# A change to a kernel

A Trainium2 kernel in raw Bass for eight cores. Each change is traced through the code before it is run; then its result is given, and at the end why.

## The inputs

From the reference program:

~~~python
D_MODEL = 2048
BATCH = 2
SEQ = 4096
DEPTH = 1
ROPE_THETA = 500000.0
EPS = 1e-6
A_GROUPS = 8
A_GROUP_DIM = 128
A_WIDTH = A_GROUPS * A_GROUP_DIM
CHUNK = 128
B_HEADS = 8
B_KV_HEADS = 2
B_HEAD_DIM = 128
B_WIDTH = B_HEADS * B_HEAD_DIM
IDX_HEADS = 16
IDX_DIM = 64
TOPK_MAX = 256
Q_BLOCK = 128
M_HEADS = 4
M_HEAD_DIM = 256
M_WIDTH = M_HEADS * M_HEAD_DIM
MEM_LEN = 256
SPLIT_SIZES = (
    A_WIDTH, A_WIDTH, A_WIDTH,
    B_WIDTH, B_KV_HEADS * B_HEAD_DIM, B_KV_HEADS * B_HEAD_DIM,
    B_WIDTH,
    IDX_HEADS * IDX_DIM, IDX_DIM, IDX_HEADS,
    M_WIDTH, M_WIDTH,
    D_MODEL, D_MODEL, D_MODEL,
)
D_IN = sum(SPLIT_SIZES)
SPLIT_OFFSETS = tuple(int(o) for o in np.cumsum(SPLIT_SIZES)[:-1])
def setup_inputs(seed: int = 0) -> dict:
    key = jax.random.key(seed)
    ks = jax.random.split(key, 24)
    f32 = jnp.float32
    nrm = lambda k, shape, scale: jax.random.normal(k, shape, f32) * scale
    L = DEPTH
    return {
        'x': jax.random.normal(ks[0], (BATCH, SEQ, D_MODEL), f32),
        'mem': jax.random.normal(ks[1], (BATCH, MEM_LEN, D_MODEL), f32),
        'positions': jnp.arange(SEQ, dtype=jnp.int32)[None, :]
                     + jax.random.randint(ks[2], (BATCH, 1), 0, 1024, dtype=jnp.int32),
        'norm_gain': 1.0 + nrm(ks[3], (L, D_MODEL), 0.01),
        'w_in': nrm(ks[4], (L, D_MODEL, D_IN), D_MODEL ** -0.5),
        'gmlp_ln_gain': 1.0 + nrm(ks[5], (L, A_WIDTH), 0.01),
        'gmlp_ln_bias': nrm(ks[6], (L, A_WIDTH), 0.01),
        'spatial_w': nrm(ks[7], (L, A_GROUPS, CHUNK, CHUNK), CHUNK ** -0.5),
        'spatial_b': 1.0 + nrm(ks[8], (L, A_GROUPS, CHUNK), 0.1),
        'w_branch_a': nrm(ks[9], (L, A_WIDTH, D_MODEL), A_WIDTH ** -0.5),
        'q_norm_gain': 1.0 + nrm(ks[10], (L, B_HEAD_DIM), 0.01),
        'k_norm_gain': 1.0 + nrm(ks[11], (L, B_HEAD_DIM), 0.01),
        'idx_k_ln_gain': 1.0 + nrm(ks[12], (L, IDX_DIM), 0.01),
        'idx_k_ln_bias': nrm(ks[13], (L, IDX_DIM), 0.01),
        'w_branch_b': nrm(ks[14], (L, B_WIDTH, D_MODEL), B_WIDTH ** -0.5),
        'mem_norm_gain': 1.0 + nrm(ks[15], (L, D_MODEL), 0.01),
        'w_mem_kv': nrm(ks[16], (L, D_MODEL, 2 * M_WIDTH), D_MODEL ** -0.5),
        'mem_q_norm_gain': 1.0 + nrm(ks[17], (L, M_HEAD_DIM), 0.01),
        'mem_k_norm_gain': 1.0 + nrm(ks[18], (L, M_HEAD_DIM), 0.01),
        'w_branch_m': nrm(ks[19], (L, M_WIDTH, D_MODEL), M_WIDTH ** -0.5),
        'w_out': nrm(ks[20], (L, D_MODEL, D_MODEL), D_MODEL ** -0.5),
    }
~~~

## The kernel

This version passes the check below. Parts that the changes do not touch are left out, as marked.

~~~python
import numpy as np
import concourse.bass as bass
import concourse.mybir as mybir
from concourse.bass_utils import run_bass_kernel_spmd
F32 = mybir.dt.float32
BF16 = mybir.dt.bfloat16
I32 = mybir.dt.int32
AF = mybir.ActivationFunctionType
ALU = mybir.AluOpType
AX = mybir.AxisListType
D = 2048
SEQ = 4096
NB = 8
NOWN = NB * 128
# ... lines 15 to 38 left out
    def mark(self, *event):
        self.n += self.step
        self.table[event] = self.n
        return self.sem
    def at(self, *event):
        return self.sem, self.table[event] if self.counted else self.table.get(event, 1)
# ... lines 45 to 54 left out
        before, self.tenant[bank] = self.tenant[bank], drained
# ... lines 56 to 59 left out
class Mem:
# ... lines 61 to 63 left out
    def tile(self, name, free, dtype):
# ... lines 65 to 73 left out
        elif len(free) == 3:
            ap = ap.rearrange("p (a b c) -> p a b c", a=free[0], b=free[1], c=free[2])
        return ap
class Prog:
# ... lines 78 to 84 left out
        self.DVE = self.counter("dve_done")
        self.POOL = self.counter("pool_done")
# ... lines 87 to 107 left out
    def declare(self):
        def di(name, shape, dt=F32):
            return self.nc.dram_tensor(name, list(shape), dt, kind="ExternalInput").ap()
# ... lines 111 to 130 left out
        self.iq_d = self.nc.dram_tensor("iq_rows", [NB, 128, 1024], BF16, kind="Internal").ap()
        self.q_d = self.nc.dram_tensor("q_rows", [NB, 128, 1024], BF16, kind="Internal").ap()
        self.y = self.nc.dram_tensor("y", [NOWN, D], F32, kind="ExternalOutput").ap()
    def plan(self):
        m = self.m = Mem(self.nc)
        self.psum = self.nc.alloc_psum_tensor("ps", [128, 8, 512], F32)
        self.ident = m.tile("ident", [128], BF16)
# ... lines 138 to 142 left out
        self.iwf = m.tile("iwf", [NB, 16], F32)
# ... lines 144 to 190 left out
        self.diag = [m.tile(f"diag{i}", [16, 128], BF16) for i in range(2)]
        self.relu = [m.tile(f"relu{i}", [2, 512], BF16) for i in range(2)]
# ... lines 193 to 214 left out
        self.qb.append(m.tile("qb1", [8, 128], BF16))
        self.zr = [m.tile(f"zr{i}", [512], BF16) for i in range(2)]
        zr_top = m.top
        self.relu.append(m.tile("relu2", [2, 512], BF16))
# ... lines 219 to 227 left out
        self.wbuf_late.append(m.tile("wl1", [16, 512], BF16))
# ... lines 229 to 239 left out
        self.vln = m.tile("vln", [NB, 1024], BF16)
# ... lines 241 to 254 left out
        self.sg.append(m.tile("sg2", [512], F32))
# ... lines 256 to 263 left out
        self.wbuf_late.append(m.tile("wl2", [16, 512], BF16))
# ... lines 265 to 270 left out
        self.wbuf_late.append(m.tile("wl3", [16, 512], BF16))
# ... lines 272 to 284 left out
        b, before = self.banks.take(name, drained)
# ... lines 286 to 303 left out
    def dve_const(self, e):
        e.memset(self.ones, 1.0).then_inc(self.DVE.mark("const", 0), 1)
        e.wait_ge(*self.POOL.at("const", 1))
        e.tensor_copy(out=self.ident, in_=self.identf).then_inc(self.DVE.mark("const", "all"), 1)
# ... lines 308 to 341 left out
    def pe_tr(self, e, t):
        e.wait_ge(*self.DVE.at("k", "xs", t))
        for half in range(2):
# ... lines 345 to 348 left out
            for c in range(8):
                kc = half * 8 + c
                i = e.transpose(out=pb[:, c * 128:(c + 1) * 128], in_=self.xs_of(t)[:, kc * 128:(kc + 1) * 128], identity=self.ident)
# ... lines 352 to 371 left out
    def pe_ktr(self, e, g):
        b, before = self.banks.take(("k", "ktr", g), (self.DVE, "k", "kT", g))
# ... lines 374 to 377 left out
        for h in range(2):
            for tt in range(4):
                i = e.transpose(out=pb[:, h * 512 + tt * 128:h * 512 + (tt + 1) * 128], in_=self.kn[g % 2][:, tt, h * 128:(h + 1) * 128], identity=self.ident)
        i.then_inc(self.PE.mark("k", "ktr", g), 1)
        b, before = self.banks.take(("k", "itr", g), (self.ACT, "k", "ikT", g))
# ... lines 383 to 386 left out
        for tt in range(4):
            i = e.transpose(out=pb[:, tt * 128:(tt + 1) * 128], in_=self.ikd[:, tt, :], identity=self.ident)
# ... lines 389 to 405 left out
    def act_keys(self, e, t):
# ... lines 407 to 411 left out
        if self.own(t):
            e.activation(out=self.iwf[:, t // 4, :], in_=ps[:, 320:336], func=AF.Copy, scale=float(0.25 * 0.125)).then_inc(self.ACT.mark("iw", t // 4), 1)
# ... lines 414 to 453 left out
    def dve_trig(self, e):
# ... lines 455 to 459 left out
        e.tensor_tensor(out=ang, in0=self.posf.unsqueeze(2).to_broadcast([128, 32, 24]), in1=self.row(R_INV).unsqueeze(1).to_broadcast([128, 32, 24]), op=ALU.mult).then_inc(self.DVE.mark("k", "tg", 0), 1)
        e.wait_ge(*self.DVE.at("k", "tg", 0))
        for which in range(2):
# ... lines 463 to 466 left out
            e.tensor_scalar(out=ki, in0=ang, scalar1=1.0 / (2 * PI), scalar2=None, op0=ALU.mult).then_inc(self.DVE.mark("k", "tg", 2 + which), 1)
# ... lines 468 to 470 left out
            e.scalar_tensor_tensor(out=rr, in0=kf, scalar=-2 * PI, in1=ang, op0=ALU.mult, op1=ALU.add).then_inc(self.DVE.mark("k", "tg", 6 + which), 1)
            e.wait_ge(*self.DVE.at("k", "tg", 6 + which))
            e.tensor_scalar(out=rr, in0=rr, scalar1=-PI, scalar2=PI, op0=ALU.max, op1=ALU.min).then_inc(self.DVE.mark("k", "ang", which), 1)
    def dve_xs(self, e, t):
# ... lines 475 to 482 left out
        e.scalar_tensor_tensor(out=self.xs_of(t), in0=self.x[t % 4], scalar=sm[:, 2:3], in1=self.gain, op0=ALU.mult, op1=ALU.mult).then_inc(self.DVE.mark("k", "xs", t), 1)
# ... lines 484 to 499 left out
    def dve_keys(self, e, t):
# ... lines 501 to 509 left out
        for h in range(2):
            e.scalar_tensor_tensor(out=self.kn[g % 2][:, tt, h * 128:(h + 1) * 128], in0=ps[:, h * 128:(h + 1) * 128], scalar=ks[:, 6 + h:7 + h], in1=self.row(R_GK), op0=ALU.mult, op1=ALU.mult).then_inc(self.DVE.mark("k", "kn", t, h), 1)
        e.tensor_scalar(out=self.ikc[g % 2][:, tt, :], in0=ps[:, 256:320], scalar1=ks[:, 0:1], scalar2=ks[:, 5:6], op0=ALU.subtract, op1=ALU.mult).then_inc(self.DVE.mark("k", "ikn", t), 1)
# ... lines 513 to 532 left out
    def pool_rope(self, e, ev, x1, x2, cos, sin, tmp, before):
# ... lines 534 to 536 left out
        e.tensor_tensor(out=a, in0=x1, in1=cos, op=ALU.mult).then_inc(self.POOL.mark(*ev, "r", 0), 1)
        e.tensor_tensor(out=b, in0=x2, in1=sin, op=ALU.mult).then_inc(self.POOL.mark(*ev, "r", 1), 1)
        e.tensor_tensor(out=c, in0=x2, in1=cos, op=ALU.mult).then_inc(self.POOL.mark(*ev, "r", 2), 1)
        e.tensor_tensor(out=d, in0=x1, in1=sin, op=ALU.mult).then_inc(self.POOL.mark(*ev, "r", 3), 1)
        e.wait_ge(*self.POOL.at(*ev, "r", 3))
        e.tensor_tensor(out=x1, in0=a, in1=b, op=ALU.subtract).then_inc(self.POOL.mark(*ev, "r", 4), 1)
        e.tensor_tensor(out=x2, in0=c, in1=d, op=ALU.add).then_inc(self.POOL.mark(*ev), 1)
    def pool_kv(self, e):
        e.wait_ge(*self.ACT.at("k", "trig", 1))
        e.wait_ge(*self.CONST.at("all"))
        for g in range(8):
            ts = slice(4 * g, 4 * g + 4)
            ikc = self.ikc[g % 2]
            e.wait_ge(*self.DVE.at("k", "ikn", 4 * g + 3))
            e.tensor_tensor(out=ikc, in0=ikc, in1=self.row(R_GIK).unsqueeze(1).to_broadcast([128, 4, 64]), op=ALU.mult).then_inc(self.POOL.mark("k", "ikg", g), 1)
            e.wait_ge(*self.POOL.at("k", "ikg", g))
            e.tensor_tensor(out=ikc, in0=ikc, in1=self.row(R_BIK).unsqueeze(1).to_broadcast([128, 4, 64]), op=ALU.add).then_inc(self.POOL.mark("k", "ikb", g), 1)
            kn = self.kn[g % 2].rearrange("p t (h d) -> p t h d", h=2)
            cosk = self.cos24[:, ts, 0:16].unsqueeze(2).to_broadcast([128, 4, 2, 16])
            sink = self.sin24[:, ts, 0:16].unsqueeze(2).to_broadcast([128, 4, 2, 16])
            tk = [r.rearrange("p (t h d) -> p t h d", t=4, h=2) for r in self.rt]
            self.pool_rope(e, ("k", "rope", g), kn[:, :, :, 0:16], kn[:, :, :, 16:32], cosk, sink, tk, ("k", "irope", g - 1) if g >= 1 else None)
            ti = [r[:, 0:32].rearrange("p (t d) -> p t d", t=4) for r in self.rt]
            self.pool_rope(e, ("k", "irope", g), ikc[:, :, 0:8], ikc[:, :, 8:16], self.cos24[:, ts, 16:24], self.sin24[:, ts, 16:24], ti, ("k", "rope", g))
            e.wait_ge(*self.POOL.at("k", "irope", g))
            if g >= 1:
                e.wait_ge(*self.PE.at("k", "itr", g - 1))
            e.tensor_copy(out=self.ikd.rearrange("p t (y d) -> p t y d", y=2), in_=ikc.unsqueeze(2).to_broadcast([128, 4, 2, 64])).then_inc(self.POOL.mark("k", "ikd", g), 1)
            if g == 4:
                self.pool_w(e, 0, self.w_in, O_IQ, 512, None)
            if g == 5:
                self.pool_w(e, 1, self.w_in, O_IQ + 512, 512, None)
    def q_where(self, u):
        return u // 8, u % 8, slice((u % 8) * 128, (u % 8 + 1) * 128)
    def pe_q(self, e):
        for u in range(32):
            ch, i, qs = self.q_where(u)
            if i == 0:
                e.wait_ge(*self.W[ch % 2].at("w", ch))
            drained = (self.ACT, "q", "n", u) if u < 16 else (self.DVE, "q", "n", u, 3)
            self.pe_proj(e, ("q", "raw", u), drained, lambda k: self.hT[:, k, qs], lambda k: self.wbuf[ch % 2][:, k, :])
            if u == 2:
                self.pe_ktr(e, 7)
            if u >= 2:
# ... lines 581 to 587 stand in the diff
        if before:
            e.wait_ge(*before[0].at(*before[1:]))
        e.wait_ge(*self.POOL.at("q", "rope", u))
        pb = self.bank_bf(b)
        for c in range(4):
            i = e.transpose(out=pb[:, c * 128:(c + 1) * 128], in_=self.qn[u % 4][:, c * 128:(c + 1) * 128], identity=self.ident)
        i.then_inc(self.PE.mark("q", "tr", u), 1)
    def act_q(self, e):
        for u in range(34):
            if u < 32:
                ch, i, qs = self.q_where(u)
                ps = self.bank(self.banks.of(("q", "raw", u)))
                e.wait_ge(*self.PE.at("q", "raw", u))
                if u < 16:
                    if u >= 4:
                        e.wait_ge(*self.PE.at("q", "tr", u - 4))
                    e.activation(out=self.qn[u % 4], in_=ps, func=AF.Copy).then_inc(self.ACT.mark("q", "n", u), 1)
                else:
                    ss = self.qss[u % 2]
                    if u >= 18:
                        e.wait_ge(*self.DVE.at("q", "n", u - 2, 3))
                    for h in range(4):
                        if h == 0:
                            e.wait_ge(*(self.ACT.at("q", "sq", u - 1, 3) if u > 16 else self.ACT.at("k", "ksq", 31, 1)))
                        else:
                            e.wait_ge(*self.ACT.at("q", "sq", u, h - 1))
                        e.activation(out=self.qsq, in_=ps[:, h * 128:(h + 1) * 128], func=AF.Square, scale=float(128 ** -0.5), accum_out=ss[:, h:h + 1]).then_inc(self.ACT.mark("q", "sq", u, h), 1)
                    e.wait_ge(*self.ACT.at("q", "sq", u, 3))
                    e.activation(out=ss[:, 4:8], in_=ss[:, 0:4], func=AF.Sqrt, bias=self.col(C_EPS), scale=1.0).then_inc(self.ACT.mark("q", "sd", u), 1)
            if u == 2:
                self.act_ikT(e, 7)
            if u == 4:
                self.act_sq(e, 32)
                self.act_sd(e, 32)
            if u in (6, 9):
                self.act_hT(e, 32 if u == 6 else 33)
# ... lines 624 to 631 stand in the diff
        pb = self.bank_bf(self.banks.of(("q", "tr", u)))
        e.wait_ge(*self.SPILL[u % 4].at(u - 4))
        e.activation(out=self.qst[u % 4], in_=pb[:, 0:512].rearrange("p (c t) -> p c t", c=4), func=AF.Copy).then_inc(self.ACT.mark("q", "T", u), 1)
    def dve_q(self, e):
        e.tensor_scalar(out=self.gqs, in0=self.row(R_GQ), scalar1=float(128 ** -0.5), scalar2=None, op0=ALU.mult).then_inc(self.DVE.mark("gqs"), 1)
        for u in range(2, 34):
            if u == 2:
                self.dve_kT(e, 7)
            if 16 <= u < 32:
                ps = self.bank(self.banks.of(("q", "raw", u)))
                ss = self.qss[u % 2]
                e.wait_ge(*self.ACT.at("q", "sd", u))
                e.reciprocal(out=ss[:, 8:12], in_=ss[:, 4:8]).then_inc(self.DVE.mark("q", "rs", u), 1)
                e.wait_ge(*self.DVE.at("q", "rs", u))
                e.wait_ge(*self.PE.at("q", "tr", u - 4))
                if u == 16:
                    e.wait_ge(*self.DVE.at("gqs"))
                for h in range(4):
                    e.scalar_tensor_tensor(out=self.qn[u % 4][:, h * 128:(h + 1) * 128], in0=ps[:, h * 128:(h + 1) * 128], scalar=ss[:, 8 + h:9 + h], in1=self.gqs, op0=ALU.mult, op1=ALU.mult).then_inc(self.DVE.mark("q", "n", u, h), 1)
            if u in (4, 7):
                self.dve_xs(e, 32 if u == 4 else 33)
            if u in (6, 9):
                self.dve_hT(e, 32 if u == 6 else 33)
            if u < 18:
                e.wait_ge(*self.PE.at("q", "tr", u - 2))
                if u >= 6:
                    e.wait_ge(*self.SPILL[(u - 2) % 4].at(u - 6))
                pb = self.bank_bf(self.banks.of(("q", "tr", u - 2)))
                e.tensor_copy(out=self.qst[(u - 2) % 4], in_=pb[:, 0:512].rearrange("p (c t) -> p c t", c=4)).then_inc(self.DVE.mark("q", "T", u - 2), 1)
    def sp_q(self, e):
        for u in range(32):
            ch, i, qs = self.q_where(u)
            e.wait_ge(*(self.DVE if u < 16 else self.ACT).at("q", "T", u))
            dst = (self.iq_d if u < 16 else self.q_d)[i, :, ch % 2 * 512:ch % 2 * 512 + 512]
            e.dma_start(out=dst, in_=self.qst[u % 4].rearrange("p c t -> p (c t)")).then_inc(self.SPILL[u % 4].mark(u), 16)
        for u in range(28, 32):
            e.wait_ge(*self.SPILL[u % 4].at(u))
    def pool_q(self, e):
        e.dma_start(out=self.cmnegb, in_=self.cmneg_d).then_inc(self.CM.mark("all"), 16)
        for u in range(32):
            ch, i, qs = self.q_where(u)
            if u in (2, 3):
                self.pool_fill_w(e, u - 2)
            if u in (8, 16):
                self.pool_w(e, ch + 1, self.w_in, O_BQ + (ch - 1) * 512, 512, ("q", "raw", u - 1))
            if u < 16:
                e.wait_ge(*self.ACT.at("q", "n", u))
                nh, hd, f0 = 8, 8, 16
            else:
                e.wait_ge(*self.DVE.at("q", "n", u, 3))
                nh, hd, f0 = 4, 16, 0
            qn = self.qn[u % 4].rearrange("p (h d) -> p h d", h=nh)
            cos = self.cos24[:, 4 * i, f0:f0 + hd].unsqueeze(1).to_broadcast([128, nh, hd])
# ... lines 685 to 690 stand in the diff
        return [(kvh, kt) for kvh in range(2) for kt in range(4 * (i + 1))]
    def idx_back(self, i, n, back):
        n -= back
        while n < 0 and i > 0:
            i -= 1
            n += 8 * (i + 1)
        return (i, n) if n >= 0 else None
    def att_back(self, i, n, back):
        n -= back
        while n < 0 and i > 0:
# ... lines 701 to 711 stand in the diff
        ticks = [("prod0", i, 0)]
        f, done = 0, []
        for n, (c, p) in enumerate(self.idx_steps(i)):
# ... lines 715 to 722 stand in the diff
                ticks.append(masks.pop(0))
            ticks += done
            done = []
            while f * steps < (n + 1 - first) * nu * 16:
                ticks += self.fill_ticks(u0 + f // 16, f % 16)
                if f % 16 == 15:
                    done = [ticks.pop()]
                f += 1
        return ticks + [("S", i, i)] + done
    def fill_ticks(self, u, k):
        ticks = [("fill", u, k)]
        if k == 15:
            if self.fill_load(u) != self.fill_load(u + 1) and self.fill_load(u) + 2 < 16:
                ticks.append(("wf", self.fill_load(u) + 2, 0))
            ticks.append(("filled", u, 0))
        return ticks
    def att_ticks(self, i):
        nt = 4 * (i + 1)
        ticks = [("logit0", i, 0)]
        for n in range(2 * nt):
            ticks.append(("att", i, n))
            if n == nt + 1:
# ... lines 745 to 752 stand in the diff
                u1 = u0 + 2 if i == NB - 2 else u0 + nu
                masks = self.mask_ticks(i)
                for f in range(32):
                    if f % 8 == 0 and masks:
                        order.append(masks.pop(0))
                    order += self.fill_ticks(u1 - 2 + f // 16, f % 16)
            order += self.att_ticks(i)
            if i == NB - 2:
                for f in range(32, 16 * (nu - 2)):
                    order += self.fill_ticks(u0 + f // 16, f % 16)
        return order
    def fill_where(self, u):
        if u < 16:
            return 0, u % 8, slice(u // 8 * 512, (u // 8 + 1) * 512)
        n = u % 16
        return u // 16, n // 2, slice((n % 2) * 512, (n % 2 + 1) * 512)
    def fill_load(self, u):
        return u // 2 if u < 16 else 8 + (u - 16) // 4
    def fill_last(self, q):
        return 2 * q + 1 if q < 8 else 16 + 4 * (q - 8) + 3
    def pool_fill_w(self, e, q):
        if q >= 2:
            e.wait_ge(*self.PE.at("fill", self.fill_last(q - 2)))
        else:
            e.wait_ge(*self.DVE.at("k", "xs", 31))
        col0 = O_BZ + q % 4 * 256 if q < 8 else O_AU + (q - 8) * 256 if q < 12 else O_AZ + (q - 12) * 256
        src = self.w_in.rearrange("(c p) n -> p c n", p=128)[:, :, col0:col0 + 256]
        e.dma_start(out=self.wf[q % 2], in_=src).then_inc(self.WF[q % 2].mark(q), 16)
    def pe_fill(self, e, u, k):
        kind, c, hs = self.fill_where(u)
        if k == 0:
            q = self.fill_load(u)
            if u == 0 or self.fill_load(u - 1) != q:
                e.wait_ge(*self.WF[q % 2].at(q))
            b, before = self.banks.take(("fill", u), (self.ACT, "filled", u), (5, 7)[u % 2])
            if before:
                e.wait_ge(*before[0].at(*before[1:]))
        wc = c % 2 * 128
        i = e.matmul(self.bank(self.banks.of(("fill", u))), lhsT=self.wf[self.fill_load(u) % 2][:, k, wc:wc + 128], rhs=self.hT[:, k, hs], start=(k == 0), stop=(k == 15))
        if k == 15:
            i.then_inc(self.PE.mark("fill", u), 1)
    def act_fill(self, e, u):
        kind, c, hs = self.fill_where(u)
        e.wait_ge(*self.PE.at("fill", u))
        if kind == 2 and u >= 34:
            e.wait_ge(*self.POOL.at("gated", u - 2))
        out = (self.BT[:, c, hs], self.AT[:, c, hs], self.zr[u % 2])[kind]
        e.activation(out=out, in_=self.bank(self.banks.of(("fill", u))), func=AF.Gelu if kind == 1 else AF.Silu).then_inc(self.ACT.mark("filled", u), 1)
    def pool_fill(self, e, u):
        kind, c, hs = self.fill_where(u)
        if kind == 2:
            e.wait_ge(*self.ACT.at("filled", u))
            e.tensor_tensor(out=self.AT[:, c, hs], in0=self.AT[:, c, hs], in1=self.zr[u % 2], op=ALU.mult).then_inc(self.POOL.mark("gated", u), 1)
    def sp_dsa(self, e):
        for i in range(NB + 2):
            if i < NB:
                if i >= 2:
                    e.wait_ge(*self.PE.at("masked", i - 2))
                e.dma_start(out=self.iqb[i % 2], in_=self.iq_d[i].rearrange("p (c t) -> p c t", c=8)).then_inc(self.IQ[i % 2].mark(i), 16)
            q = i if i < 2 else i - 2
            if i < 2 or q >= 2:
                if q >= 2:
                    e.wait_ge(*self.PE.at("sum", q - 2, 8 * (q - 1) - 1))
                e.dma_start(out=self.qb[q % 2], in_=self.q_d[q].rearrange("p (c t) -> p c t", c=8)).then_inc(self.Q[q % 2].mark(q), 16)
    def pe_prod(self, e, i, n):
        c, p = self.idx_steps(i)[n]
        b0 = n % 2 * 2
        for sub in range(2):
            b, before = self.banks.take(("prod", i, n, sub), (self.ACT, "relu", i, n), b0 + sub)
            if before:
                e.wait_ge(*before[0].at(*before[1:]))
        for sub in range(2):
            half = slice(sub * 64, (sub + 1) * 64)
            m = e.matmul(self.bank(b0 + sub), lhsT=self.iqb[i % 2][half, p, :], rhs=self.ikT[half, c * 512:(c + 1) * 512], start=True, stop=True)
        m.then_inc(self.PE.mark("prod", i, n), 1)
    def pe_idx(self, e, i, n):
        steps = self.idx_steps(i)
        c, p = steps[n]
        last = c == i
        if p == 0:
            b, before = self.banks.take(("score", i, c), (self.ACT, "S", i, c), (4, 6)[c % 2])
# ... lines 834 to 842 stand in the diff
        if p == 7 and last:
            e.wait_ge(*self.CM.at("all"))
            e.matmul(b, lhsT=self.ident, rhs=self.cmnegb, start=False, stop=True).then_inc(self.PE.mark("masked", i), 1)
    def act_relu(self, e, i, n):
        e.wait_ge(*self.PE.at("prod", i, n))
        back = self.idx_back(i, n, 3)
        if back:
            e.wait_ge(*self.PE.at("wsum", *back))
        b0 = n % 2 * 2
        e.activation(out=self.relu_of(i, n), in_=self.psum[:, b0:b0 + 2, :], func=AF.Relu).then_inc(self.ACT.mark("relu", i, n), 1)
    def relu_of(self, i, n):
        return self.relu[(4 * i * (i + 1) + n) % 3]
    def act_score(self, e, i, c):
        if i >= 2:
# ... lines 857 to 872 stand in the diff
            e.wait_ge(*DVE.at("lm", i))
            e.tensor_tensor(out=self.lmin, in0=self.lmin, in1=Sv, op=ALU.add).then_inc(DVE.mark("lm2", i), 1)
            e.wait_ge(*DVE.at("lm2", i))
            e.tensor_reduce(out=lo0, in_=self.lmin, axis=AX.X, op=ALU.min).then_inc(DVE.mark("lo", i), 1)
        else:
            e.tensor_reduce(out=self.gmax, in_=Sv.rearrange("p (j g) -> p g j", g=TOPK), axis=AX.X, op=ALU.max).then_inc(DVE.mark("gmax", i), 1)
            e.wait_ge(*DVE.at("gmax", i))
            e.tensor_reduce(out=hi0, in_=self.gmax, axis=AX.X, op=ALU.max).then_inc(DVE.mark("hi", i), 1)
            e.tensor_reduce(out=lo0, in_=self.gmax, axis=AX.X, op=ALU.min).then_inc(DVE.mark("lo", i), 1)
        e.wait_ge(*DVE.at("lo", i))
        e.tensor_tensor(out=tmp, in0=lo0, in1=lo0, op=ALU.mult).then_inc(DVE.mark("b1", i), 1)
        e.wait_ge(*DVE.at("b1", i))
        e.scalar_tensor_tensor(out=tmp, in0=hi0, scalar=hi0, in1=tmp, op0=ALU.mult, op1=ALU.add).then_inc(DVE.mark("b2", i), 1)
        e.wait_ge(*DVE.at("b2", i))
        e.tensor_scalar(out=tmp, in0=tmp, scalar1=1.0, scalar2=-1.0e-4, op0=ALU.add, op1=ALU.mult).then_inc(DVE.mark("b3", i), 1)
        e.wait_ge(*DVE.at("b3", i))
        e.tensor_tensor(out=lo0, in0=lo0, in1=tmp, op=ALU.add).then_inc(DVE.mark("b4", i), 1)
        e.wait_ge(*DVE.at("b4", i))
        e.tensor_tensor(out=tmp, in0=hi0, in1=lo0, op=ALU.subtract).then_inc(DVE.mark("b5", i), 1)
        e.wait_ge(*DVE.at("b5", i))
        e.tensor_scalar(out=tmp, in0=tmp, scalar1=1.0e-6, scalar2=None, op0=ALU.add).then_inc(DVE.mark("b6", i), 1)
        e.wait_ge(*DVE.at("b6", i))
        e.tensor_scalar(out=self.wtab, in0=self.pow2, scalar1=tmp, scalar2=None, op0=ALU.mult).then_inc(DVE.mark("b7", i), 1)
        e.wait_ge(*DVE.at("b7", i))
        e.tensor_tensor(out=mid, in0=lo0, in1=self.wtab[:, 0:1], op=ALU.add).then_inc(DVE.mark("mid", i, -1), 1)
        for k in range(NIT):
            e.wait_ge(*DVE.at("mid", i, k - 1))
            e.tensor_scalar(out=self.junkb[:, 0:nk], in0=Sv, scalar1=mid, scalar2=0.0, op0=ALU.is_ge, op1=ALU.add, accum_out=cnt).then_inc(DVE.mark("cnt", i, k), 1)
            e.wait_ge(*DVE.at("cnt", i, k))
            e.tensor_scalar(out=tmp, in0=cnt, scalar1=TOPK - 0.5, scalar2=self.wtab[:, k:k + 1], op0=ALU.is_ge, op1=ALU.mult).then_inc(DVE.mark("up", i, k), 1)
            e.wait_ge(*DVE.at("up", i, k))
            e.scalar_tensor_tensor(out=mid, in0=tmp, scalar=self.wtab[:, k + 1:k + 2], in1=mid, op0=ALU.subtract, op1=ALU.add).then_inc(DVE.mark("mid", i, k), 1)
        e.wait_ge(*DVE.at("mid", i, NIT - 1))
        e.tensor_tensor(out=thr, in0=mid, in1=self.wtab[:, NIT:NIT + 1], op=ALU.subtract).then_inc(DVE.mark("thr", i), 1)
        e.wait_ge(*DVE.at("thr", i))
        nt = 4 * (i + 1)
        n8s = [min(8, nt - c8 * 8) for c8 in range((nt + 7) // 8)]
        for c8 in range(len(n8s) + 1):
            if c8 < len(n8s):
# ... lines 912 to 914 left out
                e.tensor_scalar(out=self.negc[c8 % 2][:, 0:n8 * 128], in0=S[:, c8 * 1024:c8 * 1024 + n8 * 128], scalar1=thr, scalar2=-30000.0, op0=ALU.is_lt, op1=ALU.mult).then_inc(DVE.mark("negc", i, c8), 1)
            if c8 >= 1:
                d, n8 = c8 - 1, n8s[c8 - 1]
                e.wait_ge(*self.PE.at("mT", i, d))
                if i >= 1 and d == 0:
                    e.wait_ge(*self.PE.at("sum", i - 1, 8 * i - 1))
                pb = self.bank_bf(self.banks.of(("mT", i, d)))
                e.tensor_copy(out=self.negmT[:, d * 8:d * 8 + n8, :], in_=pb[:, 0:n8 * 128].rearrange("p (c t) -> p c t", c=n8)).then_inc(DVE.mark("negmT", i, d), 1)
    def pe_mask(self, e, i, c8):
        n8 = min(8, 4 * (i + 1) - c8 * 8)
        b, before = self.banks.take(("mT", i, c8), (self.DVE, "negmT", i, c8), (6, 7 if i < NB - 2 else 4)[c8 % 2])
# ... lines 926 to 929 left out
        for t8 in range(n8):
            m = e.transpose(out=pb[:, t8 * 128:(t8 + 1) * 128], in_=self.negc[c8 % 2][:, t8 * 128:(t8 + 1) * 128], identity=self.ident)
        m.then_inc(self.PE.mark("mT", i, c8), 1)
    def pe_logit(self, e, i, n):
        kvh, kt = self.att_steps(i)[n]
        b, before = self.banks.take(("logit", i, n), (self.ACT, "P", i, n), n % 4)
# ... lines 936 to 938 left out
        e.matmul(lg4, lhsT=self.kT[:, kvh, kt * 128:(kt + 1) * 128], rhs=self.qb[i % 2][:, 4 * kvh:4 * kvh + 4, :], start=True, stop=False)
        e.wait_ge(*self.DVE.at("negmT", i, kt // 8))
        e.matmul(lg4, lhsT=self.ident, rhs=self.negmT[:, kt, :].unsqueeze(1).to_broadcast([128, 4, 128]), start=False, stop=True).then_inc(self.PE.mark("logit", i, n), 1)
    def pe_att(self, e, i, n):
        nt = 4 * (i + 1)
        kvh, kt = self.att_steps(i)[n]
        if kt == 0:
            for name, bank in (("o", (7, 5)[kvh]), ("os", (4, 6)[kvh])):
                b, before = self.banks.take((name, i, kvh), (self.ACT, name, i, kvh), bank)
                if before:
                    e.wait_ge(*before[0].at(*before[1:]))
        e.wait_ge(*self.ACT.at("P", i, n))
        if n + 4 < 2 * nt:
            self.pe_logit(e, i, n + 4)
        e.matmul(self.bank((7, 5)[kvh]), lhsT=self.Vt[:, kt, kvh * 128:(kvh + 1) * 128], rhs=self.Pb[n % 4], start=(kt == 0), stop=(kt == nt - 1))
        e.matmul(self.bank((4, 6)[kvh]), lhsT=self.ones, rhs=self.Pb[n % 4], start=(kt == 0), stop=(kt == nt - 1)).then_inc(self.PE.mark("sum", i, n), 1)
    def act_p(self, e, i, n):
        e.wait_ge(*self.PE.at("logit", i, n))
        back = self.att_back(i, n, 4)
        if back:
            e.wait_ge(*self.PE.at("sum", *back))
        e.activation(out=self.Pb[n % 4], in_=self.bank(self.banks.of(("logit", i, n))), func=AF.Exp).then_inc(self.ACT.mark("P", i, n), 1)
    def act_fin(self, e, i, kvh):
        e.wait_ge(*self.PE.at("sum", i, 4 * (i + 1) * (kvh + 1) - 1))
        if i + kvh >= 1:
            e.wait_ge(*self.POOL.at("BT", *((i, 0) if kvh else (i - 1, 1))))
        e.activation(out=self.osb, in_=self.bank((7, 5)[kvh]), func=AF.Copy).then_inc(self.ACT.mark("o", i, kvh), 1)
        e.activation(out=self.rsum, in_=self.bank((4, 6)[kvh]), func=AF.Ln).then_inc(self.ACT.mark("os", i, kvh), 1)
        e.wait_ge(*self.ACT.at("os", i, kvh))
        e.activation(out=self.rsum, in_=self.rsum, func=AF.Exp, scale=-1.0).then_inc(self.ACT.mark("rs", i, kvh), 1)
    def pool_fin(self, e, i, kvh):
        e.wait_ge(*self.ACT.at("rs", i, kvh))
        e.tensor_tensor(out=self.osb, in0=self.osb, in1=self.rsum, op=ALU.mult).then_inc(self.POOL.mark("on", i, kvh), 1)
        e.wait_ge(*self.POOL.at("on", i, kvh))
        e.wait_ge(*self.ACT.at("filled", 7 if i < 4 else 15))
        four = lambda ap: ap.rearrange("p (h t) -> p h t", h=4)
        bt = self.BT[:, 4 * kvh:4 * kvh + 4, i * 128:(i + 1) * 128]
        e.tensor_tensor(out=bt, in0=four(self.osb), in1=bt, op=ALU.mult).then_inc(self.POOL.mark("BT", i, kvh), 1)
    def pe_dsa(self, e):
# ... lines 978 to 984 stand in the diff
                self.pe_idx(e, i, n)
            elif kind == "mask":
                self.pe_mask(e, i, n)
            elif kind == "fill":
                self.pe_fill(e, i, n)
            elif kind == "logit0":
                e.wait_ge(*self.Q[i % 2].at(i))
                for m in range(4):
                    self.pe_logit(e, i, m)
            elif kind == "att":
                self.pe_att(e, i, n)
    def act_dsa(self, e):
        for kind, i, n in self.dsa_order():
            if kind == "idx":
                self.act_relu(e, i, n)
            elif kind == "S":
                self.act_score(e, i, n)
            elif kind == "att":
                self.act_p(e, i, n)
            elif kind == "fin":
                self.act_fin(e, i, n)
# ... lines 1006 to 1018 stand in the diff
            elif kind == "wf":
                self.pool_fill_w(e, i)
            elif kind == "mask" and i == NB - 1 and n == 0:
                self.pool_weight(e, "km", 0)
                self.pool_weight(e, "vm", 0)
    def weights(self):
        w = {}
        w["km", 0] = (0, self.w_mkv, 0, ("fill", 47))
        w["vm", 0] = (1, self.w_mkv, 1024, ("masked", 7))
        w["mq", 0] = (2, self.w_in, O_MQ, ("sum", 7, 63))
        w["km", 1] = (0, self.w_mkv, 512, ("km", "raw", 1, 1))
        w["vm", 1] = (1, self.w_mkv, 1536, ("vm", 0, 1))
        w["mq", 1] = (0, self.w_in, O_MQ + 512, ("km", "raw", 3, 1))
        w["mz", 0] = (1, self.w_in, O_MZ, ("vm", 1, 1))
        w["mz", 1] = (2, self.w_in, O_MZ + 512, ("mq", "raw", 3, 1))
        w["av", 0] = (0, self.w_in, O_AV, ("mq", "raw", 7, 1))
        w["av", 1] = (1, self.w_in, O_AV + 512, ("M", "z", 7))
        for q in range(12):
            col = (O_GB, O_GM, O_GA)[q % 3] + q // 3 * 512
            free = ("y", 8 * (q - 2) + 7) if q >= 3 else (("M", "z", 15), ("A", "v", 7, 0), ("A", "v", 7, 1))[q]
            w["g", q] = (2 if q == 0 else (q + 1) % 2, self.w_in, col, free)
        for q in range(4):
            w["out", q] = ((3, 1, 0, 3)[q], self.w_out, q * 512, (None, ("y", 87), ("y", 95), ("out", 7))[q])
        return w
    def pool_weight(self, e, *name):
        slot, dram, col0, free = self.weights()[name]
        if free is not None:
            e.wait_ge(*self.PE.at(*free))
        src = dram.rearrange("(c p) n -> p c n", p=128)[:, :, col0:col0 + 512]
        e.dma_start(out=self.wbuf_late[slot], in_=src).then_inc(self.WL[slot].mark(*name), 16)
    def w_buf(self, *name):
        return self.wbuf_late[self.weights()[name][0]]
    def pe_weight(self, e, *name):
        e.wait_ge(*self.WL[self.weights()[name][0]].at(*name))
    def gate_where(self, n):
        return n // 8, n // 2, slice((n % 2) * 512, (n % 2 + 1) * 512)
    def gate_on_vector(self, n):
        return (n // 2 % 4 + n % 2) % 2 == 0
# ... lines 1057 to 1069 left out
    def dve_gate_unit(self, e, site, XT, n, after=None):
        if self.gate_on_vector(n):
# ... lines 1072 to 1075 left out
            e.tensor_tensor(out=XT[:, c, hs], in0=XT[:, c, hs], in1=self.zr[n % 4], op=ALU.mult).then_inc(self.DVE.mark(site, "gated", n), 1)
    def pool_gate_unit(self, e, site, XT, n, after=None):
        if not self.gate_on_vector(n):
# ... lines 1079 to 1082 left out
            e.tensor_tensor(out=XT[:, c, hs], in0=XT[:, c, hs], in1=self.zr[n % 4], op=ALU.mult).then_inc(self.POOL.mark(site, "gated", n), 1)
# ... lines 1084 to 1091 left out
        b, before = self.banks.take((site, "ss", u), (self.ACT, site, "ln", u))
# ... lines 1093 to 1116 left out
    def dve_mnorm(self, e, site, u):
        n = self.norm_width(site)
        e.wait_ge(*self.ACT.at(site, "rstd", u))
        for dc in range(2):
            dst = self.kmT[:, 2 * u + dc, :] if site == "km" else self.mqT[:, 2 * (u // 2) + dc, self.half_of(u)]
            gain = self.col(C_GMK0 + dc) if site == "km" else self.gms[:, dc:dc + 1]
            e.scalar_tensor_tensor(out=dst, in0=self.bank(self.banks.of((site, "raw", u, dc)))[:, 0:n], scalar=gain, in1=self.msd[u % 2][:, 0:n], op0=ALU.mult, op1=ALU.mult).then_inc(self.DVE.mark(site, "n", u, dc), 1)
# ... lines 1124 to 1157 left out
        b, before = self.banks.take(("ms", u), (self.ACT, "mln", u))
# ... lines 1159 to 1249 left out
    def dve_mem(self, e):
        e.tensor_scalar(out=self.gms[:, 0:2], in0=self.col(C_GMQ0, 2), scalar1=float(256 ** -0.5), scalar2=None, op0=ALU.mult).then_inc(self.DVE.mark("gms"), 1)
# ... lines 1252 to 1254 left out
        for u in range(8):
            for dc in range(2):
                e.wait_ge(*self.PE.at("mo", u, dc))
                e.wait_ge(*self.ACT.at("mrs", u))
                e.tensor_tensor(out=self.MT[:, 2 * (u // 2) + dc, self.half_of(u)], in0=self.bank(self.banks.of(("mo", u, dc))), in1=self.msd[u % 2], op=ALU.mult).then_inc(self.DVE.mark("MT", u, dc), 1)
# ... lines 1260 to 1272 left out
    def sp_gmlp(self, e):
        e.wait_ge(*self.PE.at("sum", NB - 1, 8 * NB - 1))
# ... lines 1275 to 1278 left out
    def pool_gmlp(self, e):
# ... lines 1280 to 1283 left out
        for i in range(NB):
            t1 = self.vt[i % 3]
            e.wait_ge(*self.DVE.at("vn", i))
            e.tensor_tensor(out=t1, in0=t1, in1=self.lng, op=ALU.mult).then_inc(self.POOL.mark("vg", i), 1)
# ... lines 1288 to 1292 left out
    def pe_gmlp(self, e):
        for i in range(NB):
# ... lines 1295 to 1311 left out
    def act_gmlp(self, e):
        for i in range(NB):
# ... lines 1314 to 1321 left out
    def dve_gmlp(self, e):
        e.wait_ge(*self.POOL.at("tril"))
        e.tensor_copy(out=self.wsT, in_=self.wsf).then_inc(self.DVE.mark("wsT"), 1)
        for i in range(NB):
# ... lines 1326 to 1336 left out
            e.tensor_scalar(out=self.vt[i % 3], in0=self.gv, scalar1=sm[:, 12:13], scalar2=sm[:, 15:16], op0=ALU.subtract, op1=ALU.mult).then_inc(self.DVE.mark("vn", i), 1)
            if i >= 2:
                self.dve_sg(e, i - 2)
    def dve_sg(self, e, i):
# ... lines 1341 to 1344 left out
        for gh in range(2):
# ... lines 1346 to 1349 left out
            e.tensor_tensor(out=self.AT[:, gh * 4:(gh + 1) * 4, qs], in0=t1.rearrange("p (g t) -> p g t", g=4), in1=self.AT[:, gh * 4:(gh + 1) * 4, qs], op=ALU.mult).then_inc(self.DVE.mark("sgu", i, gh), 1)
# ... lines 1351 to 1377 left out
    def pe_merge(self, e):
        for n in range(96):
# ... lines 1380 to 1384 left out
            if n == 0:
                e.wait_ge(*self.POOL.at("BT", NB - 1, 1))
# ... lines 1387 to 1398 left out
    def act_merge(self, e):
        for n in range(96):
            e.wait_ge(*self.PE.at("g", n))
            if n == 0:
                e.wait_ge(*self.DVE.at("vn", NB - 1))
# ... lines 1404 to 1406 left out
    def dve_merge(self, e):
        for n in range(96):
# ... lines 1409 to 1419 left out
            e.tensor_tensor(out=dst, in0=self.bank(self.banks.of(("y", n))), in1=self.sg[n % 3], op=ALU.mult).then_inc(self.DVE.mark("gy", n), 1)
            if n == 1:
                self.dve_sg(e, 7)
    def out_where(self, n):
        dch, i = n // NB, n % NB
# ... lines 1425 to 1528 left out
def _get_prog():
    if not _PROG:
        _PROG.append(build_program())
    return _PROG[0]
def make_in_maps(x, mem, positions, norm_gain, w_in, gmlp_ln_gain, gmlp_ln_bias, spatial_w, spatial_b, w_branch_a,
# ... lines 1534 to 1558 left out
    for c in range(8):
        b, j = c // 4, c % 4
        own = np.concatenate([np.arange((j + 4 * i) * 128, (j + 4 * i + 1) * 128) for i in range(NB)])
        tiles = [[4 * i + j] + [4 * i + q for q in range(4) if q != j] for i in range(NB)]
        order = np.concatenate([np.arange(t * 128, (t + 1) * 128) for grp in tiles for t in grp])
        cm = np.zeros((128, 4, 128), np.float32)
        for n, q in enumerate(tiles[0]):
            if q > j:
                cm[:, n, :] = NEG
            elif q == j:
                cm[:, n, :] = np.where(tt[None, :] <= tt[:, None], 0.0, NEG)
        m = dict(shared)
        m["xall"] = np.ascontiguousarray(x[b][order])
        m["xown"] = np.ascontiguousarray(x[b][own])
        m["pos"] = np.ascontiguousarray(positions[b][order].reshape(32, 128).T)
        m["memx"] = mem[b]
        m["cmneg"] = cm.reshape(128, 512)
        in_maps.append(m)
    return in_maps
def kernel(**inputs):
# ... lines 1579 to 1582 left out
    for c in range(8):
        b, j = c // 4, c % 4
        yc = np.asarray(res.results[c]["y"])
        for i in range(NB):
# ... lines 1587 to 1589 left out
~~~

## The check

Each version is built for the chip and then run in the instruction-level simulator with its race detector on. The run must end, and the outputs must be finite and agree with the reference within bounds. A version can fail by a data race, a semaphore race, a deadlock, NaN or inf, wrong values, a read of memory that it has not written, or a refusal by the build. The simulator fills memory that was never written with NaN and refuses most reads of bytes that still belong to an earlier tile.

## Change 1, to the kernel above

~~~diff
--- before.py
+++ after.py
@@ -581,7 +581,11 @@
                 self.pe_qtr(e, u - 2)
             if u in (6, 9):
                 self.pe_tr(e, 32 if u == 6 else 33)
-        self.pe_qtr(e, 30)
+        for u in range(self.QFILL):
+            for k in range(16):
+                self.pe_fill(e, u, k)
+            if u == 1:
+                self.pe_qtr(e, 30)
         self.pe_qtr(e, 31)
     def pe_qtr(self, e, u):
         b, before = self.banks.take(("q", "tr", u), (self.DVE, "q", "T", u) if u < 16 else (self.ACT, "q", "T", u))
@@ -624,8 +628,12 @@
             if u == 7:
                 self.act_sq(e, 33)
                 self.act_sd(e, 33)
+            if u == 32:
+                self.act_fill(e, 0)
+                self.act_fill(e, 1)
             if u >= 18:
                 self.act_qT(e, u - 2)
+        self.act_fill(e, 2)
     def act_qT(self, e, u):
         ch, i, qs = self.q_where(u)
         e.wait_ge(*self.PE.at("q", "tr", u))
@@ -685,6 +693,7 @@
             sin = self.sin24[:, 4 * i, f0:f0 + hd].unsqueeze(1).to_broadcast([128, nh, hd])
             tmp = [r[:, u % 2 * 64:u % 2 * 64 + 64].rearrange("p (h d) -> p h d", h=nh) for r in self.rt]
             self.pool_rope(e, ("q", "rope", u), qn[:, :, 0:hd], qn[:, :, hd:2 * hd], cos, sin, tmp, ("q", "rope", u - 2) if u >= 2 else ("k", "ikd", 7))
+        self.pool_fill_w(e, 2)
     def idx_steps(self, i):
         return [(c, p) for c in range(i + 1) for p in range(8)]
     def att_steps(self, i):
@@ -701,11 +710,12 @@
             i -= 1
             n += 8 * (i + 1)
         return (i, n) if n >= 0 else None
-    FILL = (2, 4, 2, 2, 3, 4, 4, 4, 23)
+    QFILL = 3
+    FILL = (0, 3, 2, 2, 3, 4, 4, 4, 23)
     def mask_ticks(self, i):
         return [("mask", i, c8) for c8 in range((4 * (i + 1) + 7) // 8)]
     def idx_ticks(self, i):
-        u0, nu = sum(self.FILL[:i]), self.FILL[i]
+        u0, nu = self.QFILL + sum(self.FILL[:i]), self.FILL[i]
         masks = self.mask_ticks(i - 2) if i >= 2 else []
         first = 8 if i >= 2 else 0
         steps = 8 * (i + 1) - first
@@ -715,8 +725,6 @@
             ticks.append(("idx", i, n))
             if p == 1 and c > 0:
                 ticks.append(("S", i, c - 1))
-            if n == 8 and i < NB - 1:
-                ticks.append(("diag", i + 1, 0))
             if n == 0 and i >= 3:
                 ticks.append(("fin", i - 3, 1))
             if p % 2 == 1 and masks:
@@ -745,8 +753,8 @@
                 ticks.append(("fin", i, 0))
         return ticks + ([("fin", i, 1)] if i + 3 >= NB else [])
     def dsa_order(self):
-        order = [("diag", 0, 0), ("diag", 1, 0)] + self.idx_ticks(0) + self.idx_ticks(1)
-        u0, nu = sum(self.FILL[:NB]), self.FILL[NB]
+        order = self.idx_ticks(0) + self.idx_ticks(1)
+        u0, nu = self.QFILL + sum(self.FILL[:NB]), self.FILL[NB]
         for i in range(NB):
             order += self.idx_ticks(i + 2) if i + 2 < NB else []
             if i >= NB - 2:
@@ -834,9 +842,11 @@
             if before:
                 e.wait_ge(*before[0].at(*before[1:]))
         b = self.bank(self.banks.of(("score", i, c)))
-        e.wait_ge(*self.ACT.at("relu", i, n))
-        if n + 2 < len(steps):
-            self.pe_prod(e, i, n + 2)
+        if n % 2 == 0:
+            e.wait_ge(*self.ACT.at("relu", i, n + 1))
+            if n + 2 < len(steps):
+                self.pe_prod(e, i, n + 2)
+                self.pe_prod(e, i, n + 3)
         for sub in range(2):
             m = e.matmul(b, lhsT=self.diag[i % 2][:, 2 * p + sub, :], rhs=self.relu_of(i, n)[:, sub, :], start=(p + sub == 0), stop=(p == 7 and sub == 1 and not last))
         m.then_inc(self.PE.mark("wsum", i, n), 1)
@@ -857,16 +867,18 @@
             e.wait_ge(*self.DVE.at("negc", i - 2, (4 * (i - 1) + 7) // 8 - 1))
         e.wait_ge(*(self.PE.at("masked", i) if c == i else self.PE.at("wsum", i, 8 * c + 7)))
         e.activation(out=self.Sb[i % 2][:, c * 512:(c + 1) * 512], in_=self.bank(self.banks.of(("score", i, c))), func=AF.Copy).then_inc(self.ACT.mark("S", i, c), 1)
-    def pool_diag(self, e, i):
+    def dve_diag(self, e, i):
         if i >= 2:
             e.wait_ge(*self.PE.at("masked", i - 2))
-        e.tensor_tensor(out=self.diag[i % 2], in0=self.ident.unsqueeze(1).to_broadcast([128, 16, 128]), in1=self.iwf[:, i, :].unsqueeze(2).to_broadcast([128, 16, 128]), op=ALU.mult).then_inc(self.POOL.mark("diag", i), 1)
+        e.tensor_tensor(out=self.diag[i % 2], in0=self.ident.unsqueeze(1).to_broadcast([128, 16, 128]), in1=self.iwf[:, i, :].unsqueeze(2).to_broadcast([128, 16, 128]), op=ALU.mult).then_inc(self.DVE.mark("diag", i), 1)
     def dve_bis(self, e, i):
         S, nk = self.Sb[i % 2], 512 * (i + 1)
         Sv = S[:, 0:nk]
         hi0, lo0, mid, cnt, tmp, thr = (self.bis[:, j:j + 1] for j in range(6))
         DVE = self.DVE
         e.wait_ge(*self.ACT.at("S", i, i))
+        if i + 2 < NB:
+            self.dve_diag(e, i + 2)
         if i == 0:
             e.tensor_reduce(out=hi0, in_=Sv, axis=AX.X, op=ALU.max).then_inc(DVE.mark("hi", i), 1)
             e.tensor_scalar(out=self.lmin, in0=Sv, scalar1=-1.0e29, scalar2=2.0e30, op0=ALU.is_lt, op1=ALU.mult).then_inc(DVE.mark("lm", i), 1)
@@ -978,7 +990,7 @@
         for kind, i, n in self.dsa_order():
             if kind == "prod0":
                 e.wait_ge(*self.IQ[i % 2].at(i))
-                e.wait_ge(*self.POOL.at("diag", i))
+                e.wait_ge(*self.DVE.at("diag", i))
                 self.pe_prod(e, i, 0)
                 self.pe_prod(e, i, 1)
             elif kind == "idx":
@@ -1006,13 +1018,13 @@
             elif kind == "filled":
                 self.act_fill(e, i)
     def dve_dsa(self, e):
+        self.dve_diag(e, 0)
+        self.dve_diag(e, 1)
         for i in range(NB):
             self.dve_bis(e, i)
     def pool_dsa(self, e):
         for kind, i, n in self.dsa_order():
-            if kind == "diag":
-                self.pool_diag(e, i)
-            elif kind == "fin":
+            if kind == "fin":
                 self.pool_fin(e, i, n)
             elif kind == "filled":
                 self.pool_fill(e, i)
~~~

### Trace

1. The hunks in order.
- `pe_q`: 48 fill matmuls (units 0, 1, 2) go between raw 31 and the last transposes; banks 5 and 7, `wf`, `hT`.
- `act_q`: `act_fill` 0 and 1 at u = 32, and 2 after the loop; writes `BT`.
- `pool_q`: `pool_fill_w(2)` after the loop; `wf[0]`, `WF[0]`.
- `QFILL`, `FILL`, `u0` offsets; the "diag" ticks go.
- `pe_idx`: waits and products by pairs; banks 0 to 3.
- `pool_diag` becomes `dve_diag`, called at the start of `dve_dsa` and in `dve_bis`; `prod0` waits on DVE.

2. Fill counts. Old sum: 2+4+2+2+3+4+4+4+23 = 48. New: 3 + (0+3+2+2+3+4+4+4+23) = 48. The tail starts at 3+22 = 25, as before (25). For i = 0, nu = 0 and `while f * steps < (n + 1 - first) * nu * 16` is 0 < 0, so there are no fills. For i = 1, steps = 16, giving three matmuls per step; at most one unit ends per step, so `done` loses nothing. Last trip: f stops at 48. Closed.

3. Weight loads. Units 0 and 1 use load 0, 2 and 3 use load 1. `pe_fill` waits on `WF` at u = 0 and u = 2. Load 2 formerly came from the tick after unit 1, which no longer exists; `self.pool_fill_w(e, 2)` supplies it after `PE.at("fill", 1)`. Unit 3 is in idx 1 and ends load 1, so its tick issues load 3; unit 4 waits on load 2. Each load occurs once.

4. Does the end of the q phase deadlock?
- PE: raw 31, tr 29, fill 0, fill 1, tr 30, fill 2, tr 31.
- ACT: T 29, fill 0, fill 1, T 30, T 31, fill 2.
- Pool: rope 31, then load 2 after fill 1. Rope 30 and 31 precede that wait in Pool's stream and need only DVE n 30 and 31, which need raw 30 and 31 and tr 26 and 27.

One path would close a cycle: if tr 31 rotated into bank 5, it would wait for `filled` 2, which ACT issues after T 31. The body of `take` is left out. The printed callers without a bank number can be counted, taking eight banks in rotation: per-tile takes in the key phase come 32 at a time, ktr and itr are 8 each, raw and tr 32 each, and `pe_tr` for 32 and 33 gives 4 (two halves each). That is 4 modulo 8, so from a start of 0 raw 31, tr 29, tr 30, tr 31 get banks 0, 1, 2, 3. Under that reading bank 5 is not hit. If numbered takes also advanced the rotation, tr 30 would be in 4 and tr 31 in 6; still not 5. No cycle follows from printed lines, though the rotation itself is unseen.

5. PSUM tenants of the early fills. Fill 0 in bank 5 and fill 1 in bank 7 wait on `before`, the drain of the previous tenant; every earlier tenant up to raw 31 and tr 29 is drained without needing a later PE step. Fill 2 reuses bank 5 and waits for `filled` 0, issued at ACT's u = 32. Unit 3 in bank 7 waits for `filled` 1. The Trainium skill's PSUM page demands a guard by bank and quadrant; the tenant wait supplies it. Each fill begins with `start=(k == 0)` and no other group opens in that bank meanwhile.

6. `BT` written earlier: could its bytes still be in use? ACT waits on PE fill 0, after raw 31 in PE's order, and the skill's TensorE page says matmuls complete in program order, so reads of `hT` and `wbuf` by raw 31 are finished. Whether `BT` shares bytes with `qst`, `qn` or `rt` is settled in omitted plan lines. No printed line shows a share.

7. `pe_idx` by pairs. `prod0` issues products 0 and 1. At n = 0 PE waits relu 1, issues 2 and 3, sums 0; at n = 1 it sums 1, covered by the relu 1 wait. Middle, n = 8: relu 9, products 10 and 11. Last pair, n = len-2: nothing further; len is 8(i+1), even, so n+3 never overruns. Product n+2 overwrites the banks relu n read, n+3 those of relu n+1; both `before` waits are met by the relu n+1 wait.

8. Can relu n+1 depend on wsum n? With three `relu` buffers, relu n+1 waits for wsum n-2, already issued. ACT ticks between even n and n+1 are `filled` (its PE fill was in step n-1) and, at n = 0, `fin(i-3, 1)`, whose sums PE issued in att i-3. That fin needs Pool's BT(i-3, 0), which needs `filled` 7 or 15. Units through 7 end by idx 2 (3+0+3+2 = 8), ahead of att 0; through idx 6 the total is 21, above 15. No cycle.

9. Shared bank 7 between fills and masks: for i ≥ 2 fills start at `first = 8`, while at most three masks go at n = 1, 3, 5. In idx 1 there are no masks. No fill is open when a mask takes the bank.

10. `dve_diag` operands: `ident` BF16 and `iwf` F32, both SBUF with 128 partitions, output BF16 SBUF. The skill's Vector pages allow elementwise work with fp32 compute inside, and both inputs start in quadrant 0.

Who writes `iwf`? ACT's `("iw", 0..7)`, in the key phase. DVE last waited `ACT.at("q", "sd", 31)`, a later count on the same engine counter. `ident` is DVE's own, and DVE has waited on later DVE counts such as `("q", "rs", 31)`. The skill's warning about same-engine reads is met by those waits.

11. Order for reuse and liveness. diag i+2 overwrites buffer i%2 after `masked(i)`, PE's last matmul of block i, which follows every wsum of i. PE's `prod0` of block 3 waits for diag 3 inside bis 1, so bis 0 must finish: its masks are in idx 2, before. For block 4, bis 1 must finish: masks 1 in idx 3, and sum(0, 7) in att 0. For block 7, bis 4 must finish: masks 4 in idx 6 and sums of att 3, both earlier. diag 7 in bis 5 waits masked 5. No cycle.

12. Waits that went with Pool's diag. PE's wait on Pool also proved rope 31 complete; `pe_qtr(31)` still waits for rope 31. Pool lost its `masked` waits, but weight loads keep their own `PE.at` waits and fin keeps `ACT.at("rs", ...)`. Whether DVE can write diag 0 and 1 before rope 31 ends depends on lines left out; it would matter only if `diag` shared bytes with rope scratch, which no printed line shows.

13. No printed access fails. The riskiest new access is fill 2 in bank 5 ahead of tr 31, closed by the bank count of step 4 to the extent that it can be counted; next are the earlier writes to `BT` and `diag`, whose placement is not printed. The pairing closes on `e.wait_ge(*self.ACT.at("relu", i, n + 1))`. The forecast is a pass, with the remaining risk in the rotation and the overlays.

Verdict before the run: it passes the check (chance of passing: 79 in 100).

### Result

The version passed the check.

## Why change 1 passed

A near version deadlocked:

~~~text
DeadlockException: Deadlock detected!
simulate(): machine quiescent with 5 timeline(s) still parked — deadlock:
  Core 0: PE waits for ACT, ACT waits for PE.
  Core 0: PE is stuck at I-2900 (EventSemaphore, just before kernel.py:797): act_done (Sem101) is 359 and must be >= 361. ACT I-13224 (Activation, kernel.py:640) would add 1, but comes 2 instructions after I-13222, where ACT is stuck; 928 more instructions would add to it.
[cut]
~~~

From that version to this one:

~~~diff
--- before.py
+++ after.py
@@ -629,8 +629,10 @@
                 self.act_sq(e, 33)
                 self.act_sd(e, 33)
+            if u == 32:
+                self.act_fill(e, 0)
+                self.act_fill(e, 1)
             if u >= 18:
                 self.act_qT(e, u - 2)
-        for u in range(self.QFILL):
-            self.act_fill(e, u)
+        self.act_fill(e, 2)
     def act_qT(self, e, u):
         ch, i, qs = self.q_where(u)
~~~

The place that could most easily break is `fill` 2. `pe_fill` takes bank `(5, 7)[u % 2]`, so unit 2 reuses unit 0's bank and must wait for `filled` 0. PE issues unit 2 before `self.pe_qtr(e, 31)`, while ACT's `act_qT` 31 waits for `tr` 31. ACT must therefore drain unit 0 before it parks on `tr` 31.

The lines under `if u == 32:` do that. `act_fill` 0 and 1 stand before `act_qT` 30, and PE issues units 0 and 1 before `tr` 30. Unit 2 alone is drained after the loop; by then T 31 has run.

The near version drained all units after the loop. Its PE stops at I-2900 with `act_done` at 359, needing 361. ACT is stuck at I-13222, and I-13224, an activation, comes 2 instructions later. The two missing increments fit T 31 (360) and `filled` 0 (361). The message names the parked engines and counts. By the hunk's line numbers, line 640 of the near version is the activation in `act_qT`, behind its two waits, so I-13222 is the first of them, the wait for PE; the parked fill needs a count two ahead, which can only be `filled` 0 after T 31, so that wait is for `tr` 31. The deciding rule comes from the code: each engine runs its stream in order, so a bank's drain must not stand behind a wait for work that PE issues after that bank's next take.

On a chip. No chip run of this version is shown, and a pass in the simulator leaves that open.

The trace in hindsight. The forecast was right. Step 5 decided it: "Fill 2 reuses bank 5 and waits for `filled` 0, issued at ACT's u = 32". Step 13 is incomplete where it says of fill 2 ahead of `tr` 31 "closed by the bank count of step 4": that count only keeps `tr` 31 out of bank 5, while the drain of unit 0 at `u == 32`, which step 5 has, removes the cycle that the near run met. The recounted figures hold: 48 units, tail at 25, banks 0 to 3 or 4 and 6, 21 units through idx 6. Step 4's rotation rested on left-out lines; steps 6 and 12 left the placement of `BT` and `diag` open. The pass settles these for the checked run.

To carry over. When work that reuses a PSUM bank is moved ahead of another transfer on PE, check that the consumer drains the bank's first tenant before it waits for anything PE issues after the second take.
